# A change to a kernel

A Trainium2 kernel in Tile for eight cores. Each change is traced through the code before it is run; then its result is given, and at the end why.

## The inputs

From the reference program:

~~~python
D_MODEL = 1024
BATCH = 1
SEQ = 128
DEPTH = 2
DEC_BATCH = 1
DEC_SEQ = 128
PAST_LEN = 128
GRID_W = 64
N_HEADS = 4
QK_NOPE = 128
QK_ROPE = 64
V_DIM = 128
Q_LORA = 384
KV_LORA = 256
POOL_W = 512
POOL_GROUPS = 4
POOL_WINDOWS = (2, 4, 8, 16)
POOL_CH = POOL_W // POOL_GROUPS
D_MIX = N_HEADS * V_DIM + POOL_W
D_IN = Q_LORA + KV_LORA + QK_ROPE + POOL_W
D_FF = 2816
N_EXPERTS = 8
TOP_K = 2
D_FF_EXPERT = 3584
N_DENSE = (DEPTH + 1) // 2
N_MOE = DEPTH // 2
ROPE_BASE = 10000.0
EPS = 1e-6
Q_BLOCK = 128
kernel_name = "hymba_mla_pool_prefix_dit_step"
_drawn_inputs = setup_float32
def setup_float32(seed: int = 0) -> dict:
    key = jax.random.key(0)
    ks = iter(jax.random.split(key, 32))
    f32 = jnp.float32
    def nrm(shape, fan_in, mult=1.0):
        return jax.random.normal(next(ks), shape, f32) * (mult * fan_in ** -0.5)
    def gain(shape):
        return 1.0 + 0.02 * jax.random.normal(next(ks), shape, f32)
    return {
        "x_prompt": jax.random.normal(next(ks), (BATCH, SEQ, D_MODEL), f32),
        "x_sample": jax.random.normal(next(ks), (DEC_BATCH, DEC_SEQ, D_MODEL), f32),
        "c": jax.random.normal(next(ks), (DEC_BATCH, D_MODEL), f32),
        "cache_ckv": jax.random.normal(next(ks), (DEC_BATCH, DEPTH, PAST_LEN, KV_LORA), f32),
        "cache_kpe": jax.random.normal(next(ks), (DEC_BATCH, DEPTH, PAST_LEN, QK_ROPE), f32),
        "c_ctx": jax.random.normal(next(ks), (D_MODEL,), f32),
        "norm1_g": gain((DEPTH, D_MODEL)),
        "norm2_g": gain((DEPTH, D_MODEL)),
        "w_ada": nrm((DEPTH, D_MODEL, 6 * D_MODEL), D_MODEL, 0.5),
        "b_ada": 0.02 * jax.random.normal(next(ks), (DEPTH, 6 * D_MODEL), f32),
        "w_in": nrm((DEPTH, D_MODEL, D_IN), D_MODEL),
        "q_norm_g": gain((DEPTH, Q_LORA)),
        "kv_norm_g": gain((DEPTH, KV_LORA)),
        "w_uq": nrm((DEPTH, Q_LORA, N_HEADS * (QK_NOPE + QK_ROPE)), Q_LORA),
        "w_ukv": nrm((DEPTH, KV_LORA, N_HEADS * (QK_NOPE + V_DIM)), KV_LORA),
        "w_pool": nrm((DEPTH, POOL_GROUPS, POOL_CH, POOL_CH), POOL_CH),
        "pool_scale": gain((DEPTH, POOL_W)),
        "w_out": nrm((DEPTH, D_MIX, D_MODEL), D_MIX),
        "ffn_w_gate": nrm((N_DENSE, D_MODEL, D_FF), D_MODEL),
        "ffn_w_up": nrm((N_DENSE, D_MODEL, D_FF), D_MODEL),
        "ffn_w_down": nrm((N_DENSE, D_FF, D_MODEL), D_FF),
        "moe_w_router": nrm((N_MOE, D_MODEL, N_EXPERTS), D_MODEL),
        "moe_w_gate": nrm((N_MOE, N_EXPERTS, D_MODEL, D_FF_EXPERT), D_MODEL),
        "moe_w_up": nrm((N_MOE, N_EXPERTS, D_MODEL, D_FF_EXPERT), D_MODEL),
        "moe_w_down": nrm((N_MOE, N_EXPERTS, D_FF_EXPERT, D_MODEL), D_FF_EXPERT),
        "final_norm_g": gain((D_MODEL,)),
    }
def setup_float32(seed=0):
    import zlib
    import numpy as np
    out = dict(_drawn_inputs(seed))
    spreads = {}
    factors = {'cache_kpe': 3.466,
     'norm1_g': 2.874,
     'norm2_g': 3.145,
     'q_norm_g': 7.433,
     'kv_norm_g': 2.89,
     'pool_scale': 5.742,
     'final_norm_g': 2.796}
    for name, (base, spread) in spreads.items():
        noise = np.random.default_rng([zlib.crc32(name.encode()), seed]).standard_normal(out[name].shape)
        drawn = base * np.exp(spread * noise) if base else spread * noise
        out[name] = __import__('jax').numpy.asarray(drawn.astype(out[name].dtype))
    for name, factor in factors.items():
        out[name] = (out[name] * factor).astype(out[name].dtype)
    return out
def setup_inputs():
    return {k: jnp.asarray(v).astype(jnp.bfloat16) for k, v in setup_float32(0).items()}
~~~

## The kernel

This version passes the check below. Parts that the changes do not touch are left out, as marked.

~~~python
from contextlib import ExitStack
import ml_dtypes
import numpy as np
from concourse import mybir, bass
AF = mybir.ActivationFunctionType
ALU = mybir.AluOpType
AX = mybir.AxisListType
ET = mybir.EngineType
BF = mybir.dt.bfloat16
F32 = mybir.dt.float32
G = [list(range(8))]
# ... lines 12 to 18 stand in the diff
(E_SEL, E_OH, E_NEG, E_OWN, E_TB, E_SC, F_END) = (0, 8, 16, 24, 32, 40, 48)
def _table():
    t = np.zeros((8, 128, E_END), np.float32)
    f = np.zeros((8, 128, F_END), np.float32)
    half = 32
    tok = np.arange(128)
    fr = 10000.0 ** (-np.arange(0, half, 2, dtype=np.float32) / half)
    ar = (tok // 64).astype(np.float32)[:, None] * fr
    ac = (tok % 64).astype(np.float32)[:, None] * fr
# ... lines 28 to 34 left out
    for r in range(8):
# ... lines 36 to 48 left out
        f[r, :, E_SEL:E_SEL + 8] = (i[:, None] % 8 == j[None, :])
# ... lines 50 to 76 left out
def kernel(tc, ins, outs):
    nc = tc.nc
    V, S, GP, PE = nc.vector, nc.scalar, nc.gpsimd, nc.tensor
    SYNC = mybir.DependencyInfo(mybir.DependencyClass.Sync, mybir.DependencyReason.DATA)
    FB = [(0, 128), (128, 128), (256, 96)]
    def load(out, in_, limit=None):
# ... lines 83 to 95 left out
        recent.append((b.ins.name, n))
# ... lines 97 to 102 left out
    with ctx:
        P = ctx.enter_context(tc.sbuf_pool(name="p", bufs=1))
        WK = ctx.enter_context(tc.sbuf_pool(name="wk", bufs=2))
        RG = ctx.enter_context(tc.sbuf_pool(name="ring", bufs=NSLOT))
        PG = ctx.enter_context(tc.psum_pool(name="pg", bufs=3))
        p1 = ctx.enter_context(ExitStack())
        PA = p1.enter_context(tc.psum_pool(name="pa", bufs=1))
        PS = p1.enter_context(tc.psum_pool(name="ps", bufs=2))
        ctx.enter_context(tc.manual_schedule(engines={ET.PE, ET.Activation, ET.DVE, ET.Pool, ET.SP}))
        def T(shape, dt, name):
            return P.tile(list(shape), dt, name=name)
        def pg(dt=F32):
            return PG.tile([128, 512 if dt == F32 else 1024], dt, name="g")
        PSp = [PS]
        def ps(dt=F32, w=512):
            return PSp[0].tile([128, w], dt, name="s")
# ... lines 119 to 124 left out
        sV = (pidV >> 2).with_bounds(min_val=0, max_val=1)
# ... lines 126 to 131 left out
        S.dma_start(out=t16[:], in_=t16d[:, :])
# ... lines 133 to 140 left out
        S.dma_start(out=vt1[0:96, :], in_=ins["b_ada"].rearrange("l (k p) -> (l k) p", p=128))
        S.dma_start(out=vt1[96:112, :], in_=ins["norm1_g"].rearrange("l (k p) -> (l k) p", p=128))
        tab = T([128, E_END], F32, "tab")
        fl = T([128, F_END], F32, "fl")
# ... lines 145 to 147 left out
        nc.sync.dma_start(out=fl[:], in_=fld[bass.ds(pidS, 1), :, :].rearrange("a p f -> p (a f)"))
# ... lines 149 to 152 left out
        GP.dma_start(out=vtb[8:14, :], in_=ins["q_norm_g"].rearrange("l (k p) -> (l k) p", p=128))
        GP.dma_start(out=vtb[14:18, :], in_=ins["kv_norm_g"].rearrange("l (k p) -> (l k) p", p=128))
        GP.dma_start(out=vtb[18:20, :], in_=ins["pool_scale"][:, :])
        GP.dma_start(out=vtb[20:36, :], in_=ins["norm2_g"].rearrange("l (k p) -> (l k) p", p=128))
        GP.dma_start(out=vtb[0:8, :], in_=ins["final_norm_g"][:].rearrange("(k p) -> k p", p=128))
        W = [{} for _ in range(2)]
        def load_in(l):
            w = W[l]
# ... lines 161 to 168 left out
        def load_u(l):
            w = W[l]
            src = ins["w_in"][l].rearrange("(k p) c -> p k c", p=128)
            w["u"] = cut(small, 1024 * l, 8, 128)
            load(w["u"], src[:, :, bass.ds(pid4 * 128 + 704, 128)])
        def load_small(l):
            w = W[l]
            w["uq"] = cut(small, 3072 + 576 * l, 3, 192)
            load(w["uq"], ins["w_uq"][l].rearrange("(k p) c -> p k c", p=128))
            w["ukv"] = cut(small, 4224 + 512 * l, 2, 256)
            load(w["ukv"], ins["w_ukv"][l].rearrange("(k p) c -> p k c", p=128))
# ... lines 180 to 185 left out
        def load_out(l):
            w = W[l]
# ... lines 188 to 191 left out
        wfd = cut(slots[3], 0, 3, 1024)
        wr = T([128, 8], BF, "wr")
        load_in(0)
        def moe_pieces():
            for ci in range(NCH):
                t = slot()
                wg, wu, wd = cut(t, 0, 8, 256), cut(t, 2048, 8, 256), cut(t, 4096, 2, 1024)
                chunks.append((wg, wu, wd))
                f0 = ci * 256
                for d_, nm in ((wg, "moe_w_gate"), (wu, "moe_w_up")):
                    src = ins[nm][0, 0].rearrange("(k p) f -> p k f", p=128)
                    for h_ in range(2):
                        yield d_[:, 4 * h_:4 * h_ + 4, :], src[:, 4 * h_:4 * h_ + 4, f0:f0 + 256]
                src = ins["moe_w_down"][0, 0, f0:f0 + 256].rearrange("(k p) c -> p k c", p=128)
                for h_ in range(2):
                    yield wd[:, h_:h_ + 1, :], src[:, h_:h_ + 1, :]
        chunks = []
        pieces = moe_pieces()
        def moe_load(n, limit=None):
            for _ in range(n):
                nxt = next(pieces, None)
                if nxt is None:
                    return
                load(nxt[0], nxt[1], limit)
        def win1():
            load_small(0)
            load_u(0)
            nc.sync.dma_start(out=tab[:], in_=tabd[bass.ds(pidS, 1), :, :].rearrange("a p f -> p (a f)"))
            for h_ in range(2):
                load(wadaB0[:, 4 * h_:4 * h_ + 4], adas[0][:, 4 * h_:4 * h_ + 4, bass.ds(pidS * 512 + 2048, 512)])
            for h_ in range(4):
                load(wada1[:, 2 * h_:2 * h_ + 2], adas[1][:, 2 * h_:2 * h_ + 2, bass.ds(pidS * 768, 768)])
# ... lines 224 to 227 left out
                load(wfg[:, 4 * h_:4 * h_ + 4], fgs[:, 4 * h_:4 * h_ + 4])
            for h_ in range(4):
                load(wfu[:, 2 * h_:2 * h_ + 2], fus[:, 2 * h_:2 * h_ + 2], TRICKLE)
        def win2():
# ... lines 232 to 254 stand in the diff
        kc = T([128, 8], F32, "kc")
        for i, v_ in enumerate([1024 * EPS, 384 * EPS, 256 * EPS, 0.5 * float(np.log(2.0)), float(np.log(16.0)), 0.0]):
            V.memset(kc[:, i:i + 1], v_)
        K1024, K384, K256, KL2, KL16, K0 = [kc[:, i:i + 1] for i in range(6)]
        wsrc = T([128, 512], BF, "wsrc")
        V.memset(wsrc[:], 0.5)
        ones = T([128, 128], BF, "ones")
# ... lines 262 to 269 stand in the diff
        sgs = [T([128, C], BF, f"sg{i}") for i in range(2)]
# ... lines 271 to 278 stand in the diff
        CS = tab[:, E_CS:E_CS + 128]
        def warm(n):
            for i in range(n):
                PE.matmul(WPS[:], lhsT=wsrc[:, 0:128], rhs=wsrc[:], start=True, stop=True)
        lnt = [0]
        def rpow(dst, src, bias, e, post=K0):
            n = dst.shape[0]
            tmp = WK.tile([128, 256], F32, name="lntmp")
            t_ = tmp[0:n, 0:dst.shape[1]]
            S.activation(t_, src, AF.Ln, bias=bias[0:n])
            S.activation(dst, t_, AF.Exp, bias=post[0:n], scale=e)
        def ag(dst, src, pat, kind="repeat"):
            with tc.collective(replica_groups=G, shared_outs=list(dst), sems=len(dst)) as cc:
                incs = []
                for d, s_, p_, sem in zip(dst, src, pat, cc.sems):
                    kw = {"rearrange": p_} if p_.startswith("A2A") is True else {"repeat": p_}
                    if p_.startswith("A2A"):
                        kw = {"rearrange": p_[4:]}
                    incs.append(cc.remote_dma_broadcast_einops(d, s_, remote_sem=sem, **kw))
                for d, i_, sem in zip(dst, incs, cc.sems):
                    cc.wait_inc(sem, i_, acquire=[d])
        AGP = "R p f -> S p R f"
        ROWS = "R p f -> S (R p) f"
        A2A = "A2A R p S f -> S p R f"
        mod = [T([128, 48, 2], F32, f"mod{l}") for l in range(2)]
        S.preload_act_table_set("silu_and_others")
        warm(4)
        cond = T([128, 2, 8], BF, "cond")
        tp = ps(BF)
        PE.transpose(tp[:, 0:16], vta[:], ident[0:16, 0:16])
        S.activation(cond[:], tp[:, 0:16], AF.Silu)
        S.preload_act_table_set("natural_log_exp_and_others")
        warm(4)
        v1T = T([128, 112], F32, "v1T")
        tp = ps(BF)
        PE.transpose(tp[:, 0:112], vt1[:], ident[0:112, 0:112])
        V.tensor_copy(v1T[:], tp[:, 0:112])
        def ada_pe(w, nb):
            p = ps()
# ... lines 318 to 324 left out
        def add_bias(l, raw, b0, n):
            return V.tensor_tensor(mod[l][:, b0:b0 + n, :], raw.rearrange("p r (b c) -> p (r b) c", c=2),
                            v1T[:, 48 * l + b0:48 * l + b0 + n].unsqueeze(2).to_broadcast([128, n, 2]), ALU.add)
        stA = T([128, 4], F32, "stA")
        rvA = T([128, 8, 4], F32, "rvA")
        ada_mm(wadaA0, 2, stA[:])
        ag([rvA[:]], [stA[:]], [AGP])
        idA = T([128, 2, 128], BF, "idA")
# ... lines 333 to 339 stand in the diff
                    PE.matmul((ACB if h_ else ACA)[:, (k % 4) * 128:(k % 4 + 1) * 128], lhsT=xin[:, s, k * 128:(k + 1) * 128], rhs=idA[:, s, :],
                              start=(s == 0), stop=(s == 1))
            hv = (ACB if h_ else ACA)[:].rearrange("p (a b) -> p a b", a=4)
            b = V.tensor_copy(xT[:, 4 * h_:4 * h_ + 4, :], hv)
            S.activation(sqx[:, 4 * h_:4 * h_ + 4, :], hv, AF.Square)
        window(b, win1)
        xown = T([128, 2, 128], BF, "xown")
        V.tensor_copy(xown[:], xin[:, :, bass.ds(pidV * 128, 128)])
        nps = ps()
        for k in range(8):
            PE.matmul(nps[:, 0:128], lhsT=ones[:], rhs=sqx[:, k, :], start=(k == 0), stop=(k == 7))
        Rb0 = T([128, 128], BF, "Rb0")
        rpow(Rb0[:], nps[:, 0:128], K1024, -0.5)
        tp = ps(BF)
        for s in range(2):
            PE.transpose(tp[:, s * 128:(s + 1) * 128], xown[:, s, :], ident)
        xres = T([128, 2, 128], F32, "xA")
        V.tensor_copy(xres[:], tp[:, 0:256])
        xn = T([128, 8, 128], BF, "o1")
        V.tensor_tensor(xn[:], xT[:], Rb0[:].unsqueeze(1).to_broadcast([128, 8, 128]), ALU.mult)
        vbT = T([128, 36], F32, "vbT")
        tp = ps(BF)
        PE.transpose(tp[:, 0:36], vtb[:], ident[0:36, 0:36])
        V.tensor_copy(vbT[:], tp[:, 0:36])
# ... lines 364 to 372 left out
        V.tensor_scalar(mrow[0:1, 128:256], ones[0:1, :], fl[0:1, E_SC + 4:E_SC + 5], None, ALU.mult)
        si = T([128, C], BF, "si")
        GP.memset(si[:], 0.0)
        GP.memset(si[32:33, :], 1.0)
        def perm(dst, src):
            d = dst.rearrange("p k (a b c) -> p k a b c", a=2, b=2)
            s_ = src.rearrange("p k (a b c) -> p k a b c", a=2, b=2)
            for a in range(2):
                V.tensor_copy(d[:, :, a, 0, :], s_[:, :, a, 1, :])
# ... lines 382 to 400 stand in the diff
            for j in range(2):
                PE.transpose(tp[:, j * 128:(j + 1) * 128], w["cckv"][:, j * 128:(j + 1) * 128], ident)
            PE.transpose(tp[:, 256:384], w["ckpe"][:].rearrange("p a b -> p (a b)"), ident)
            V.tensor_copy(cT[:], tp[:, 0:256])
            V.tensor_copy(kk[:, 128:256], tp[:, 256:384])
            p = ps()
            for j in range(2):
                PE.matmul(p[:, 0:128], lhsT=w["ukv"][:, j, 0:128], rhs=cT[:, j, :], start=(j == 0), stop=(j == 1))
            for j in range(2):
                PE.matmul(p[:, 128:256], lhsT=cT[:, j, :], rhs=w["ukv"][:, j, 128:256], start=(j == 0), stop=(j == 1))
            V.tensor_copy(kT[:, 128:256], p[:, 0:128])
            V.tensor_copy(v[:, 1, :], p[:, 128:256])
# ... lines 413 to 419 stand in the diff
        prep_kr(0)
        warm(5)
        add_bias(0, rvA[:], 0, 16)
        def scale32(l, g, b0, name):
            t = T([128, 8, 2], F32, name)
            V.scalar_tensor_tensor(t[:], mod[l][:, b0:b0 + 8, :], 1.0, g.unsqueeze(2).to_broadcast([128, 8, 2]), ALU.add, ALU.mult)
# ... lines 426 to 428 left out
        V.tensor_scalar(gs1o[:], gs1[:, :, bass.ds(sV, 1)].rearrange("p k a -> p (k a)"), 32.0, None, ALU.mult)
        sh1o = T([128, 8], F32, "sh1o")
        V.tensor_copy(sh1o[:], mod[0][:, 0:8, bass.ds(sV, 1)].rearrange("p k a -> p (k a)"))
        H0 = T([128, 8, 128], BF, "H")
# ... lines 433 to 437 left out
        def mixer(l, H, st, early, mid, mid2, wait_work):
            w = W[l]
            q2t = pg()
            PR = {"kr": ACA[:, 0:128], 3: ACA[:, 128:256], 4: ACA[:, 256:384],
                  0: ACB[:, 0:128], 1: ACB[:, 128:256], 2: q2t[:, 0:128]}
            def shift(b):
                c0 = 640 if b == "kr" else b * 128
                PE.matmul(PR[b], lhsT=st["brow"][0:1, c0:c0 + 128], rhs=st["rinv"], start=False, stop=True)
            def proj(b):
                o = PR[b]
                for k in range(8):
                    lw = w["kr"][:, k, :] if b == "kr" else w["in"][:, k, b * 128:(b + 1) * 128]
                    PE.matmul(o, lhsT=lw, rhs=H[:, k, :], start=(k == 0), stop=(k == 7 and st is None))
                if st is not None:
# ... lines 452 to 455 left out
            kv = ACA[:, 128:384].rearrange("p (a b) -> p a b", a=2)
            q01 = ACB[:, 0:256].rearrange("p (a b) -> p a b", a=2)
            if st is None:
                proj(3)
                proj(4)
                proj("kr")
            else:
                for i, b in enumerate((3, 4, "kr")):
                    for k in range(8):
                        lw = w["kr"][:, k, :] if b == "kr" else w["in"][:, k, b * 128:(b + 1) * 128]
                        PE.matmul(PR[b], lhsT=lw, rhs=H[:, k, :], start=(i == 0 and k == 0), stop=False, skip_group_check=True)
                    if i == 0:
                        st.update(st["make"]())
                for b in (3, 4, "kr"):
                    c0 = 640 if b == "kr" else b * 128
                    PE.matmul(PR[b], lhsT=st["brow"][0:1, c0:c0 + 128], rhs=st["rinv"], start=False, stop=True, skip_group_check=True)
            V.tensor_copy(cT[:, 3:5, :], kv)
            S.activation(sq[:, 3:5, :], kv, AF.Square)
            V.tensor_tensor(ks[:], PR["kr"], CS if st is None else st["CSR"], ALU.mult)
# ... lines 475 to 481 left out
            sp_ = ps()
            for k in range(2):
                PE.matmul(sp_[:, 0:128], lhsT=ones[:], rhs=sq[:, 3 + k, :], start=(k == 0), stop=(k == 1 and st is None))
            if st is not None:
                PE.matmul(sp_[:, 0:128], lhsT=ones[0:1, :], rhs=st["eprow"], start=False, stop=True)
            rkv = T([128, 128], F32, "m_rkv")
            rpow(rkv[:], sp_[:, 0:128], K256 if st is None else K0, -0.5, KL16)
            kp = pg()
            for k in range(2):
                PE.matmul(kp[:, 0:128], lhsT=w["ukvs"][:, k, 0:128], rhs=cT[:, 3 + k, :], start=(k == 0), stop=(k == 1))
            for k in range(2):
                PE.matmul(kp[:, 128:256], lhsT=cT[:, 3 + k, :], rhs=w["ukvs"][:, k, 128:256], start=(k == 0), stop=(k == 1))
# ... lines 494 to 497 left out
            V.tensor_tensor(w["kT"][:, 0:128], kp[:, 0:128], rkv[:], ALU.mult)
            u_ = pg()
            for k in range(8):
                PE.matmul(u_[:, 0:128], lhsT=H[:, k, :], rhs=w["u"][:, k, :], start=(k == 0), stop=(k == 7))
            u = T([128, 128], BF, "m_u")
            qp = pg()
            for b in range(2):
                for k in range(3):
                    PE.matmul(qp[:, b * 128:(b + 1) * 128], lhsT=w["uqs"][:, k, b * 128:(b + 1) * 128],
                              rhs=cT[:, k, :], start=(k == 0), stop=(k == 2))
            S.copy(w["kk"][:, 0:128], kp[:, 256:384])
            qr = T([128, 128], BF, "m_qr")
            qn = T([128, 128], BF, "m_qn")
            S.copy(qn[:], qp[:, 0:128])
            V.tensor_tensor(qr[:], qp[:, 128:256], CS, ALU.mult)
            if st is None:
                V.tensor_copy(u[:], u_[:, 0:128])
            else:
                V.tensor_scalar(u[:], u_[:, 0:128], st["rtok"], None, ALU.mult)
# ... lines 517 to 521 left out
            rpow(rs[:], sp_[:, 128:130], K384 if st is None else st["lnb"], -0.5, KL2)
            sc = pg()
            PE.matmul(sc[:, 0:256], lhsT=ones[0:1, :], rhs=mrow[:], start=True, stop=False)
            PE.matmul(sc[:, 0:256], lhsT=qn[:], rhs=w["kT"][:], start=False, stop=False)
            PE.matmul(sc[:, 0:256], lhsT=qr[:], rhs=w["kk"][:], start=False, stop=True)
            u2 = ps()
# ... lines 528 to 537 left out
            S.activation(w["v"][:, 0, :], kp[:, 128:256], AF.Copy, scale=rs[:, 1:2])
            S.activation(mix[:, 1, :], u2[:, 128:256], AF.Copy, scale=psc[l])
# ... lines 540 to 545 left out
            pt = ps(BF)
            for j in range(2):
                PE.transpose(pt[:, j * 128:(j + 1) * 128], pn[:, j * 128:(j + 1) * 128], ident)
            pT = T([128, 256], BF, "m_pT")
            V.tensor_copy(pT[:], pt[:, 0:256])
            op = pg()
# ... lines 552 to 558 stand in the diff
                V.scalar_tensor_tensor(cn[:, k, :], rkv[:], kg[l][:, k:k + 1], cT[:, 3 + k, :], ALU.mult, ALU.mult)
            tp = ps(BF)
            for k in range(2):
                PE.transpose(tp[:, k * 128:(k + 1) * 128], cn[:, k, :], ident)
            PE.transpose(tp[:, 256:320], w["kk"][0:64, 0:128], ident[0:64, 0:64])
            oc = T([128, 320], BF, f"oc{l}")
            V.tensor_copy(oc[:], tp[:, 0:320])
            w["oc"] = oc
            wait_work()
            ma = mixa[:].rearrange("p (s h) (j t) -> p s h j t", s=2, j=2)
            yp = pg()
            yv = yp[:, 0:256].rearrange("p (s t) -> p s t", s=2)
# ... lines 571 to 576 left out
            return yp
# ... lines 578 to 587 left out
        def fold_base(gs, base):
            xg_ = T([128, 2, 128], F32, "xgs")
            for s in range(2):
                GP.tensor_scalar(xg_[:, s, :], base[:, s, :], gs[:, s:s + 1], None, ALU.mult)
            return xg_
        def residual(dst, yp, base, g):
            for s in range(2):
                V.scalar_tensor_tensor(dst[:, s, :], yp[:, s * 128:(s + 1) * 128], g[:, s:s + 1], base[:, s, :], ALU.mult, ALU.add)
        def stat_row(x):
            sq = T([128, 256], BF, "srsq")
            S.activation(sq[:], x[:].rearrange("p a b -> p (a b)"), AF.Square)
            p = ps()
            PE.matmul(p[0:1, 0:256], lhsT=ones[:, 0:1], rhs=sq[:], start=True, stop=True)
            r = T([1, 256], F32, "srrow")
            S.copy(r[:], p[0:1, 0:256])
# ... lines 603 to 606 left out
        mmB = {}
        def mid0():
            mmB["p"] = ada_pe(wadaB0, 4)
# ... lines 610 to 616 stand in the diff
                for k in range(8):
                    PE.matmul(p[0:cn, n * i_:n * i_ + n], lhsT=lw(k), rhs=sh(k), start=(k == 0), stop=(k == 7))
            t = T([128, 32], BF, "brt")
            V.memset(t[:], 0.0)
            nb = len(blocks)
            V.tensor_copy(t[:, 0:n * nb], p[:, 0:n * nb])
            tp = ps(BF, 1024)
            for i_, (lw, c0, cn) in enumerate(blocks):
                PE.transpose(tp[0:n, c0:c0 + cn], t[0:cn, n * i_:n * i_ + n], ident[0:cn, 0:cn])
            tot = blocks[-1][1] + blocks[-1][2]
            V.tensor_copy(dst, tp[0:n, 0:tot])
        st1 = T([128, 12], F32, "st1")
        rv1 = T([128, 8, 12], F32, "rv1")
        def wait0():
            add_bias(0, rvB[:], 16, 32)
            cx["g1"] = own_pair(mod[0][:, bass.ds(pidV + 16, 1), :], "g1o0")
            gs2 = scale32(0, n2[0], 32, "gs2_0")
            cx["g2"] = own_pair(mod[0][:, bass.ds(pidV + 40, 1), :], "g2o0")
            cx["f"] = prep_fold("f0", cx["g1"], gs2[:, bass.ds(pidV, 1), :].rearrange("p a c -> p (a c)"), xres, 32.0)
            cx["xg"] = fold_base(cx["f"][0], xres)
            V.tensor_copy(YX[:, :, 256:258], mod[0][:, 24:32, :])
            ada_mm(wada1, 6, st1[:])
            ag([rv1[:]], [st1[:]], [AGP])
        yp = mixer(0, H0, None, lambda: prep_small(0), mid0, mid02, wait0)
        Y = T([128, 2, 128], BF, "Y")
        residual(Y, yp, cx["xg"], cx["f"][1])
# ... lines 643 to 653 stand in the diff
                for k in range(8):
                    b = PE.matmul(t_[0:fn, 0:258], lhsT=wf[:, k, f0:f0 + fn], rhs=YX[:, k, :], start=(k == 0), stop=(k == 7))
                    if fi == 0 and bi == 0 and k == 0:
# ... lines 657 to 663 stand in the diff
            um = WK.tile([128, 256], F32, name="um")
            bb = WK.tile([128, 4], F32, name="bb")
            V.tensor_tensor(gm[0:fn], gp[0:fn, 0:256], Rb[0:fn], ALU.mult)
            V.tensor_copy(bb[0:fn, 0:2], gp[0:fn, 256:258])
            V.tensor_tensor(um[0:fn], upp[0:fn, 0:256], Rb[0:fn], ALU.mult)
            V.tensor_copy(bb[0:fn, 2:4], upp[0:fn, 256:258])
# ... lines 670 to 690 stand in the diff
        g2ob = own_pair(mod[1][:, bass.ds(pidV + 40, 1), :], "g2o1")
        sh2o = own_pair(mod[1][:, bass.ds(pidV + 24, 1), :], "sh2o")
        f1 = prep_fold("f1", cx["g2"], gs1b[:, bass.ds(pidV, 1), :].rearrange("p a c -> p (a c)"), x1, 32.0)
        f2 = prep_fold("f2", g1ob, gs2b[:, bass.ds(pidV, 1), :].rearrange("p a c -> p (a c)"), None, 32.0)
        fgo = T([128, 2], F32, "fgo")
        V.tensor_scalar(fgo[:], fg[:, bass.ds(pidV, 1)].to_broadcast([128, 2]), 32.0, None, ALU.mult)
# ... lines 697 to 710 stand in the diff
                b = PE.matmul(p[:, 0:256], lhsT=ident, rhs=t[:, r, :], start=(r == 0), stop=(r == 7))
                if f is not None and r == 0:
                    window(b, f)
            return p
# ... lines 715 to 736 stand in the diff
            R1 = T([128, 129], F32, "R1")
            rpow(R1[:], p[:, 0:129], K1024, -0.5)
            eprow = T([1, 128], BF, "eprow")
            V.tensor_scalar(eprow[:], p[0:1, 0:128], 1024 * EPS, 256 * EPS / 1024, ALU.add, ALU.mult)
            lnb = T([128, 1], F32, "lnb")
            V.tensor_scalar(lnb[:], p[:, 128:129], 1024 * EPS, 384 * EPS / 1024, ALU.add, ALU.mult)
            CSR = T([128, 128], F32, "CSR")
# ... lines 744 to 768 stand in the diff
        PE.matmul(lgp[0:8, 256:258], lhsT=wrf[:], rhs=sh2o[:], start=True, stop=True)
# ... lines 770 to 776 stand in the diff
            PE.transpose(tp[:, s * 128:(s + 1) * 128], Yh[:, s, :], identf[:])
# ... lines 778 to 787 stand in the diff
        for s in range(2):
            PE.matmul(p[:, 16 + s * 8:24 + s * 8], lhsT=LA[:, 256 + s:257 + s].to_broadcast([64, 128]), rhs=selb32[0:64], start=True, stop=True)
        for s in range(2):
            b = PE.matmul(p[:, s * 8:s * 8 + 8], lhsT=LA[:, s * 128:(s + 1) * 128], rhs=selb32[0:64], start=True, stop=True)
        for s in range(2):
            PE.matmul(p[:, 32 + s:33 + s], lhsT=RA[:, s * 128:(s + 1) * 128], rhs=onesf[:, 0:1], start=True, stop=True)
# ... lines 794 to 796 left out
        S.preload_act_table_set("silu_and_others")
        lb = T([128, 2, 2, 8], F32, "lb")
        lbp = p[:, 16:32].rearrange("p (s e) -> p s e", s=2)
        for i, o_ in enumerate((E_NEG, E_OWN)):
            V.tensor_tensor(lb[:, i], lbp, fl[:, o_:o_ + 8].unsqueeze(1).to_broadcast([128, 2, 8]), ALU.add)
# ... lines 802 to 809 left out
        for s in range(2):
            V.scalar_tensor_tensor(junk[:], lg[:, 0, s, :], mo[:, 1, s:s + 1], fl[:, E_TB:E_TB + 8], ALU.subtract, ALU.is_ge, accum_out=cntb[:, s:s + 1])
        selb = T([128, 2], BF, "selb")
        V.tensor_scalar(selb[:], cntb[:], 1.5, None, ALU.is_lt)
        p = ps()
# ... lines 815 to 822 left out
        n0 = T([1, 1], F32, "n0")
        off = T([128, 2], F32, "off")
        V.tensor_scalar(off[:], selb[:], -1e4, 1e4, ALU.mult, ALU.add)
# ... lines 826 to 833 stand in the diff
        for s in range(2):
            V.tensor_scalar(Sb[:, s, :], iota[:], pos[:, s:s + 1], None, ALU.is_equal)
        dv = T([128, 4], F32, "dv")
        GP.tensor_tensor(dv[:, 0:2], mo[:, 1, :], mo[:, 0, :], ALU.subtract)
        S.activation(dv[:, 2:4], dv[:, 0:2], AF.Tanh, scale=0.5)
        regs = {}
        for nm, e in (("pe", PE), ("act", S), ("dve", V)):
            n_ = e.value_load(cnt[0:1, 0:1], min_val=1, max_val=C)
            r0, r1 = e.shape_register(4), e.shape_register(5)
            e.move_shape([r0, r1], [[(1, n_)], [(1, n_), (C, 4)]])
            regs[nm] = (r0, r1)
# ... lines 845 to 862 stand in the diff
        gsl = T([128, 2], F32, "gsl")
        def slot_maps():
            tp = ps(BF)
            for j in range(2):
                for s in range(2):
                    PE.transpose(tp[:, j * 256 + s * 128:j * 256 + (s + 1) * 128], Sb[:, s, j * 128:(j + 1) * 128], ident)
            V.tensor_copy(ST[:], tp[:, 0:512].rearrange("p (a b) -> p a b", a=2))
            p = ps()
            for j in range(2):
                for s in range(2):
# ... lines 873 to 882 stand in the diff
            for b in range(2):
                fi = 2 * ci + b
                t_ = pg()
# ... lines 886 to 892 stand in the diff
                S.activation(dyn(uu[:], "act"), dyn(t_[:, C:2 * C], "act"), AF.Copy)
                V.tensor_tensor(hh[:], sg[:], uu[:], ALU.mult)
                hs[fi] = (hh, wd[:, b, :])
                if fi:
# ... lines 897 to 917 stand in the diff
                    S.activation(ys[:, j, 0:512], tpf[:, 0:512], AF.Copy, scale=gsl[:, j:j + 1])
        for dp in range(4):
            t_ = pg()
            for d in range(2):
                k = 2 * dp + d
# ... lines 923 to 930 stand in the diff
        tp = pg(BF)
        for s in range(2):
            PE.transpose(tp[:, s * 128:(s + 1) * 128], Zb[:, s, :], ident)
        x3 = T([128, 2, 128], F32, "xA")
        residual(x3, yp, x1b, g2ob)
        Zt = T([128, 256], BF, "Zt")
        S.copy(Zt[:], tp[:, 0:256])
        sq = T([128, 2, 128], BF, "sq3")
        S.activation(sq[:], x3[:], AF.Square)
        p = pg()
        for s in range(2):
# ... lines 942 to 948 stand in the diff
        V.tensor_reduce(rr[:], SA[:].rearrange("p r s -> p s r"), AX.X, ALU.add)
        r3 = T([128, 2], F32, "r3")
        rpow(r3[:], rr[:], K1024, -0.5)
        o = T([128, 8, 128], BF, "o0")
        V.tensor_scalar(o[:], ZA[:, :, 0:128], r3[:, 0:1], None, ALU.mult)
        S.dma_start(out=outs[0][0], in_=o[:].rearrange("p a b -> p (a b)"))
        o = T([128, 8, 128], BF, "o1")
        V.tensor_scalar(o[:], ZA[:, :, 128:256], r3[:, 1:2], None, ALU.mult)
        nc.sync.dma_start(out=outs[1][0], in_=o[:].rearrange("p a b -> p (a b)"))
~~~

## The check

Each version is built for the chip and then run in the instruction-level simulator with its race detector on. The run must end, and the outputs must be finite and agree with the reference within bounds. A version can fail by a data race, a semaphore race, a deadlock, NaN or inf, wrong values, a read of memory that it has not written, or a refusal by the build. The simulator fills memory that was never written with NaN and refuses most reads of bytes that still belong to an earlier tile. Tile gives a tile its slot at its first write; tiles of one tag take their slots in the order in which the code first writes them, while other ready work may be reordered; a deadlock over slots is found when the kernel is built.

## Change 1, to the kernel above

~~~diff
--- before.py
+++ after.py
@@ -12,7 +12,7 @@
 EPS = 1e-6
 C = 256
 NCH = 14
-NSLOT = 8
+NSLOT = 11
 HEAD = 1.3e6
 TRICKLE = 0.8e6
 (E_CS, E_INV, E_BAND, E_END) = (0, 128, 256, 384)
@@ -232,23 +232,23 @@
             for i_ in range(2):
                 load(wfd[:, i_, :], ins["ffn_w_down"][0, i_ * 128:(i_ + 1) * 128])
             load(wfd[0:96, 2, :], ins["ffn_w_down"][0, 256:352])
-            moe_load(4, TRICKLE)
+            moe_load(8, TRICKLE)
         def win3():
             load_small(1)
             load_in(1)
             load_u(1)
-            moe_load(4)
+            moe_load(8)
             moe_load(4, TRICKLE)
         def win4():
             load_out(1)
             load(wr[:], ins["moe_w_router"][0])
-            moe_load(2)
+            moe_load(4)
             moe_load(4, TRICKLE)
         def win5():
-            moe_load(10)
-            moe_load(4, TRICKLE)
+            moe_load(14)
+            moe_load(6, TRICKLE)
         def win6():
-            moe_load(3)
+            moe_load(4)
             moe_load(4, TRICKLE)
         def win7():
             moe_load(100)
@@ -262,8 +262,9 @@
         V.memset(ones[:], 1.0)
         x15 = T([128, 1], BF, "x15")
         V.memset(x15[:], 1.5)
-        onesf = T([8, 128], F32, "onesf")
-        V.memset(onesf[:], 1.0)
+        onesF = T([128, 128], F32, "onesF")
+        V.memset(onesF[:], 1.0)
+        onesf = onesF[0:8, :]
         ACA = PA.tile([128, 512], F32, name="aca")
         ACB = PA.tile([128, 512], F32, name="acb")
         WPS = PA.tile([128, 512], F32, name="wps")
@@ -271,8 +272,6 @@
         us = [T([128, C], BF, f"us{i}") for i in range(2)]
         for t_ in sgs + us:
             GP.memset(t_[:], 0.0)
-        yT = T([128, 8, C], BF, "yT")
-        GP.memset(yT[:], 0.0)
         iota = T([128, C], F32, "iota")
         GP.iota(iota[:], [[1, C]], base=0, channel_multiplier=0, allow_small_or_imprecise_dtypes=True)
         ident, ff, up = t16[:, 0:128], t16[:, 128:256], t16[:, 256:384]
@@ -333,7 +332,7 @@
         for s in range(2):
             V.tensor_scalar(idA[:, s, :], ident, fl[:, E_SC + s:E_SC + s + 1], None, ALU.mult)
         xT = T([128, 8, 128], BF, "o0")
-        sqx = T([128, 8, 128], BF, "xsc")
+        sqx = T([128, 8, 128], BF, "H")
         for h_ in range(2):
             for k in range(4 * h_, 4 * h_ + 4):
                 for s in range(2):
@@ -382,19 +381,19 @@
                 V.tensor_copy(d[:, :, a, 1, :], s_[:, :, a, 0, :])
         def prep_small(l):
             w = W[l]
-            uq = T([128, 3, 256], BF, f"uqs{l}")
+            uq = T([128, 3, 256], BF, "m_uqs")
             for k in range(3):
                 V.tensor_scalar(uq[:, k, 0:192], w["uq"][:, k, :], qg[l][:, k:k + 1], None, ALU.mult)
             perm(uq[:, :, 192:256], uq[:, :, 128:192])
             w["uqs"] = uq
-            ukv = T([128, 2, 256], BF, f"ukvs{l}")
+            ukv = T([128, 2, 256], BF, "m_ukvs")
             for k in range(2):
                 V.tensor_scalar(ukv[:, k, 0:128], w["ukv"][:, k, 0:128], kg[l][:, k:k + 1], None, ALU.mult)
                 V.tensor_scalar(ukv[:, k, 128:256], w["ukv"][:, k, 128:256], kg[l][:, k:k + 1], float(np.sqrt(192.0)), ALU.mult, ALU.mult)
             w["ukvs"] = ukv
-            kT = T([128, 256], BF, f"kT{l}")
-            kk = T([128, 256], BF, f"kk{l}")
-            v = T([128, 2, 128], BF, f"v{l}")
+            kT = T([128, 256], BF, "m_kT")
+            kk = T([128, 256], BF, "m_kk")
+            v = T([128, 2, 128], BF, "m_v")
             cT = T([128, 2, 128], BF, "m_ccT")
             V.tensor_copy(w["ckpe"][:, 1, :], w["ckpe"][:, 0, :])
             tp = ps(BF)
@@ -413,7 +412,7 @@
             w["kT"], w["kk"], w["v"] = kT, kk, v
         def prep_kr(l):
             w = W[l]
-            kr = T([128, 8, 128], BF, f"kr{l}")
+            kr = T([128, 8, 128], BF, "m_kr")
             V.tensor_copy(kr[:, :, 0:64], w["kpe"])
             perm(kr[:, :, 64:128], w["kpe"])
             w["kr"] = kr
@@ -552,7 +551,7 @@
             for j in range(2):
                 PE.matmul(op[:, 0:128], lhsT=w["v"][:, j, :], rhs=pT[:, j * 128:(j + 1) * 128], start=(j == 0), stop=(j == 1))
             V.tensor_copy(mix[:, 0, :], op[:, 0:128])
-            mixa = T([128, 8, 256], BF, "m_mixa")
+            mixa = T([128, 8, 256], BF, "bigA")
             ag([mixa[:]], [mix[:].rearrange("p a b -> p (a b)")], [AGP])
             cn = T([128, 2, 128], BF, "m_cn")
             for k in range(2):
@@ -610,7 +609,9 @@
         def mid02():
             V.tensor_copy(stB[:], mmB["p"][:, 0:8])
             ag([rvB[:]], [stB[:]], [AGP])
-        YX = T([128, 8, 258], BF, "YX")
+        RAF = T([128, 256], F32, "RAf")
+        GP.memset(RAF[:], 0.0)
+        YX = T([128, 2064], BF, "bigC")[:].rearrange("p (a b) -> p a b", a=8)
         def bias_rows(dst, blocks, sh, n):
             p = ps()
             for i_, (lw, c0, cn) in enumerate(blocks):
@@ -643,11 +644,16 @@
         x1 = T([128, 2, 128], F32, "x1")
         residual(x1, yp, xres, cx["g1"])
         row = stat_row(x1)
-        RA = T([8, 256], F32, "RA")
-        ag([YX[:, :, 0:256], RA[:]], [Y[:].rearrange("p a b -> p (a b)"), row[:]], [AGP, ROWS])
-        warm(4)
+        RA = RAF
+        ag([YX[:, :, 0:256], RA[0:8, :]], [Y[:].rearrange("p a b -> p (a b)"), row[:]], [AGP, ROWS])
+        warm(6)
         Rb = T([128, 256], F32, "Rb2")
         hid = T([128, 3, 256], BF, "hid")
+        sh1b = T([128, 8], BF, "sh1b")
+        def fill0():
+            add_bias(1, rv1[:], 0, 48)
+            V.tensor_copy(sh1b[:], mod[1][:, 0:8, bass.ds(sV, 1)].rearrange("p k a -> p (k a)"))
+        fill = [fill0, lambda: prep_kr(1)]
         for fi, (f0, fn) in enumerate(FB):
             gp, upp = pg(), pg()
             for (t_, wf, bi) in ((gp, wfg, 0), (upp, wfu, 1)):
@@ -657,7 +663,7 @@
                         window(b, win3)
                 if fi == 0 and bi == 0:
                     p = ps()
-                    PE.matmul(p[:, 0:256], lhsT=onesf[:], rhs=RA[:], start=True, stop=True)
+                    PE.matmul(p[:, 0:256], lhsT=onesF[:], rhs=RA[:], start=True, stop=True)
                     rpow(Rb[:], p[:, 0:256], K1024, -0.5)
                     S.preload_act_table_set("silu_and_others")
             gm = WK.tile([128, 256], F32, name="gm")
@@ -670,21 +676,31 @@
             for s in range(2):
                 cs = slice(s * 128, (s + 1) * 128)
                 S.activation(gm[0:fn, cs], gm[0:fn, cs], AF.Silu, bias=bb[0:fn, s:s + 1])
+            if fi < 2:
+                fill[fi]()
             for s in range(2):
                 cs = slice(s * 128, (s + 1) * 128)
                 V.scalar_tensor_tensor(hid[0:fn, fi, cs], um[0:fn, cs], bb[0:fn, 2 + s:3 + s], gm[0:fn, cs], ALU.add, ALU.mult)
-        fp = T([128, 8, 256], BF, "part")
+        fp = T([128, 8, 256], BF, "bigA")
+        outp = [ACA, ACB, pg(), pg()]
+        def fdown(dp, fis):
+            for d in range(2):
+                for fi in fis:
+                    fn = FB[fi][1]
+                    PE.matmul(outp[dp][:, d * 256:(d + 1) * 256], lhsT=wfd[0:fn, fi, (2 * dp + d) * 128:(2 * dp + d + 1) * 128],
+                              rhs=hid[0:fn, fi, :], start=(fi == 0 and d == 0), stop=(fi == 2), skip_group_check=True)
+        for dp in range(3):
+            fdown(dp, (0, 1))
         for dp in range(4):
-            t_ = pg()
-            for d in range(2):
-                for fi, (f0, fn) in enumerate(FB):
-                    PE.matmul(t_[:, d * 256:(d + 1) * 256], lhsT=wfd[0:fn, fi, (2 * dp + d) * 128:(2 * dp + d + 1) * 128],
-                              rhs=hid[0:fn, fi, :], start=(fi == 0), stop=(fi == 2))
-            (V.tensor_copy if dp % 2 else S.copy)(fp[:, 2 * dp:2 * dp + 2, :], t_[:].rearrange("p (a b) -> p a b", a=2))
+            fdown(dp, (2,) if dp < 3 else (0, 1, 2))
+            (V.tensor_copy if dp % 2 else S.copy)(fp[:, 2 * dp:2 * dp + 2, :], outp[dp][:].rearrange("p (a b) -> p a b", a=2))
         S.preload_act_table_set("natural_log_exp_and_others")
-        fr = T([128, 8, 256], BF, "a2ar")
+        fr = T([128, 8, 256], BF, "bigB")
         ag([fr[:]], [fp[:]], [A2A])
-        add_bias(1, rv1[:], 0, 48)
+        brow = T([1, 768], BF, "brow")
+        blocks = [(lambda k, c=c: W[1]["in"][:, k, c * 128:(c + 1) * 128], c * 128, 128) for c in range(5)]
+        blocks.append((lambda k: W[1]["kr"][:, k, :], 640, 128))
+        bias_rows(brow[:], blocks, lambda k: sh1b[:, k:k + 1], 1)
         gs1b = scale32(1, n1[1], 8, "gs1_1")
         g1ob = own_pair(mod[1][:, bass.ds(pidV + 16, 1), :], "g1o1")
         gs2b = scale32(1, n2[1], 32, "gs2_1")
@@ -697,14 +713,15 @@
         f3g = T([128, 2], F32, "f3g")
         V.tensor_tensor(f3g[:], fgo[:], g2ob[:], ALU.mult)
         xg1 = fold_base(f1[0], x1)
-        prep_kr(1)
-        sh1b = T([128, 8], BF, "sh1b")
-        V.tensor_copy(sh1b[:], mod[1][:, 0:8, bass.ds(sV, 1)].rearrange("p k a -> p (k a)"))
-        brow = T([1, 768], BF, "brow")
-        blocks = [(lambda k, c=c: W[1]["in"][:, k, c * 128:(c + 1) * 128], c * 128, 128) for c in range(5)]
-        blocks.append((lambda k: W[1]["kr"][:, k, :], 640, 128))
-        warm(2)
-        bias_rows(brow[:], blocks, lambda k: sh1b[:, k:k + 1], 1)
+        wrf = T([128, 8], F32, "wrf")
+        sh2r = T([128, 8, 128], BF, "o1")
+        GP.memset(sh2r[:], 0.0)
+        sh2b = T([128, 8, 64], BF, "sh2b")
+        GP.memset(sh2b[:], 0.0)
+        V.tensor_tensor(sh2b[:, :, 0:1], mod[1][:, 24:32, 0:1], mod[1][:, 24:32, 1:2], ALU.subtract)
+        V.tensor_copy(sh2b[:, :, 32:33], mod[1][:, 24:32, 1:2])
+        identf = T([128, 128], F32, "identf")
+        selb32 = fl[:, E_SEL:E_SEL + 8]
         def sum8(t, f=None):
             p = pg()
             for r in range(8):
@@ -715,22 +732,26 @@
         yp = sum8(fr, win4)
         Y = T([128, 2, 128], BF, "Y")
         residual(Y, yp, xg1, f1[1])
-        Yd = T([128, 8, 128], BF, "Yd")
+        Yd = T([128, 8, 128], BF, "o0")
         V.tensor_copy(Yd[:].rearrange("p (s h) t -> p s h t", s=2), Y[:].unsqueeze(2).to_broadcast([128, 2, 4, 128]))
         x2 = T([128, 2, 128], F32, "xA")
         residual(x2, yp, x1, cx["g2"])
         row = stat_row(x2)
         H1 = T([128, 8, 128], BF, "H")
-        RA1 = T([8, 256], F32, "RA")
-        ag([H1[:], RA1[:]], [Yd[:], row[:]], [A2A, ROWS])
+        RA1 = T([128, 256], F32, "RAf")[0:8, :]
+        ag([H1[:], RA1], [Yd[:], row[:]], [A2A, ROWS])
         prep_small(1)
+        tp = ps(BF, 1024)
+        for k in range(8):
+            PE.transpose(tp[0:64, k * 128:(k + 1) * 128], sh2b[:, k, :], ident)
+        V.tensor_copy(sh2r[0:64], tp[0:64, 0:1024].rearrange("p (a b) -> p a b", a=8))
         warm(3)
         window(PE.matmul(WPS[:, 0:128], lhsT=H1[:, 0, :], rhs=ident, start=True, stop=True), win5)
         def make():
             RAo = T([8, 128], F32, "RAo")
             V.tensor_copy(RAo[:], RA1[:, bass.ds(sV * 128, 128)])
             p = ps()
-            PE.matmul(p[:, 0:128], lhsT=onesf[:], rhs=RAo[:], start=True, stop=True)
+            PE.matmul(p[:, 0:128], lhsT=onesf, rhs=RAo[:], start=True, stop=True)
             PE.matmul(p[:, 128:129], lhsT=RAo[:], rhs=onesf[:, 0:1], start=True, stop=True)
             rinv1 = T([1, 128], BF, "rinv1")
             rpow(rinv1[:], p[0:1, 0:128], K1024, 0.5)
@@ -744,25 +765,13 @@
             V.tensor_tensor(CSR[:], R1[:, 0:128], CS, ALU.mult)
             return dict(rinv=rinv1[:], CSR=CSR[:], rtok=R1[:, 128:129], eprow=eprow[:], lnb=lnb[:])
         st = dict(brow=brow, make=make)
-        wrf = T([128, 8], F32, "wrf")
-        sh2r = T([128, 8, 128], BF, "sh2r")
-        GP.memset(sh2r[:], 0.0)
-        sh2b = T([128, 8, 64], BF, "sh2b")
-        GP.memset(sh2b[:], 0.0)
-        identf = T([128, 128], F32, "identf")
-        selb32 = fl[:, E_SEL:E_SEL + 8]
-        def wait1():
+        def early1():
             V.tensor_copy(wrf[:], wr[:])
             V.tensor_copy(identf[:], ident)
-            V.tensor_tensor(sh2b[:, :, 0:1], mod[1][:, 24:32, 0:1], mod[1][:, 24:32, 1:2], ALU.subtract)
-            V.tensor_copy(sh2b[:, :, 32:33], mod[1][:, 24:32, 1:2])
+        def wait1():
             cx["xg2"] = fold_base(f2[0], x2)
-            tp = ps(BF, 1024)
-            for k in range(8):
-                PE.transpose(tp[0:64, k * 128:(k + 1) * 128], sh2b[:, k, :], ident)
-            V.tensor_copy(sh2r[0:64], tp[0:64, 0:1024].rearrange("p (a b) -> p a b", a=8))
-            warm(2)
-        yp = mixer(1, H1, st, lambda: None, lambda: None, lambda: None, wait1)
+            warm(3)
+        yp = mixer(1, H1, st, early1, lambda: None, lambda: None, wait1)
         Yh = T([128, 2, 128], F32, "Yh")
         residual(Yh, yp, cx["xg2"], f2[1])
         lgp = ps()
@@ -770,7 +779,7 @@
         PE.matmul(lgp[0:8, 0:256], lhsT=wrf[:], rhs=Yh[:].rearrange("p a b -> p (a b)"), start=True, stop=True)
         lgs = T([8, 258], F32, "lgs")
         S.copy(lgs[:], lgp[0:8, 0:258])
-        x1b = T([128, 2, 128], F32, "x1b")
+        x1b = T([128, 2, 128], F32, "x1")
         residual(x1b, yp, x2, g1ob)
         tp = ps()
         for s in range(2):
@@ -778,10 +787,10 @@
         row = stat_row(x1b)
         Yt = T([128, 2, 128], BF, "Y")
         V.tensor_copy(Yt[:], tp[:, 0:256].rearrange("p (a b) -> p a b", a=2))
-        YTA = T([128, 8, 256], BF, "YA")
-        RA = T([8, 256], F32, "RA")
+        YTA = T([128, 8, 256], BF, "bigB")
+        RA = T([128, 256], F32, "RAf")[0:8, :]
         LA = T([64, 258], F32, "LA")
-        ag([LA[:], RA[:], YTA[:]], [lgs[:], row[:], Yt[:].rearrange("p a b -> p (a b)")], [ROWS, ROWS, AGP])
+        ag([LA[:], RA, YTA[:]], [lgs[:], row[:], Yt[:].rearrange("p a b -> p (a b)")], [ROWS, ROWS, AGP])
         xg3 = fold_base(fgo, x1b)
         warm(4)
         p = ps()
@@ -826,8 +835,8 @@
         V.tensor_copy(n0[:], p[0:1, 3:4])
         pos = T([128, 2], F32, "pos")
         V.tensor_tensor(pos[:], off[:], p[:, 0:2], ALU.add)
-        Sr = T([128, 2, C], BF, "Sr")
-        Sb = T([128, 2, C], BF, "Sb")
+        Sr = WK.tile([128, 2, C], BF, name="gm")
+        Sb = WK.tile([128, 2, C], BF, name="um")
         for s in range(2):
             V.tensor_scalar(Sr[:, s, :], iota[:], pos[:, s:s + 1], rt6[:, s:s + 1], ALU.is_equal, ALU.mult)
         V.tensor_scalar(si[0:1, :], iota[0:1, :], n0[:, 0:1], None, ALU.is_lt)
@@ -845,18 +854,19 @@
         p1.close()
         PY = ctx.enter_context(tc.psum_pool(name="py", bufs=1, reuse_waits="tile"))
         PSp[0] = ctx.enter_context(tc.psum_pool(name="ps2", bufs=1, reuse_waits="tile"))
-        YAC = PY.tile([128, 8, C], F32, name="yac")
+        yac = [PY.tile([128, 4, C], F32, name=f"yac{i}") for i in range(2)]
         def dyn(ap, e, i=0):
             return ap.shape_from_register(regs[e][i])
-        xg = T([128, 8, C], BF, "xg")
+        xg = [T([128, 8, 128], BF, n_)[:].rearrange("p (a b) c -> p a (b c)", b=2) for n_ in ("o0", "H")]
         for k in range(8):
+            o_ = yac[k // 4][:, k % 4, :]
             for s in range(2):
-                PE.matmul(dyn(YAC[:, k, :], "pe"), lhsT=YTA[:, k, s * 128:(s + 1) * 128], rhs=dyn(Sr[:, s, :], "pe"), start=(s == 0), stop=False)
-            PE.matmul(dyn(YAC[:, k, :], "pe"), lhsT=sh2r[:, k, :], rhs=dyn(si[:], "pe"), start=False, stop=True)
+                PE.matmul(dyn(o_, "pe"), lhsT=YTA[:, k, s * 128:(s + 1) * 128], rhs=dyn(Sr[:, s, :], "pe"), start=(s == 0), stop=False)
+            PE.matmul(dyn(o_, "pe"), lhsT=sh2r[:, k, :], rhs=dyn(si[:], "pe"), start=False, stop=True)
             if k == 3:
-                S.activation(dyn(xg[:, 0:4, :], "act", 1), dyn(YAC[:, 0:4, :], "act", 1), AF.Copy)
+                S.activation(dyn(xg[0], "act", 1), dyn(yac[0][:], "act", 1), AF.Copy)
             if k == 7:
-                V.tensor_copy(dyn(xg[:, 4:8, :], "dve", 1), dyn(YAC[:, 4:8, :], "dve", 1))
+                V.tensor_copy(dyn(xg[1], "dve", 1), dyn(yac[1][:], "dve", 1))
         gtb = T([128, 2], BF, "gtb")
         GP.tensor_scalar(gtb[:], dv[:, 2:4], 0.5, 0.5, ALU.mult, ALU.add)
         ST = T([128, 2, 256], BF, "ST")
@@ -873,10 +883,11 @@
                     PE.matmul(p[:, j:j + 1], lhsT=Sb[:, s, j * 128:(j + 1) * 128], rhs=gtb[:, s:s + 1], start=(s == 0), stop=(s == 1))
             V.tensor_copy(gsl[:], p[:, 0:2])
         hs = {}
+        yT = [T([128, 8, 128], BF, n_)[:].rearrange("p (a b) c -> p a (b c)", b=2) for n_ in ("m_kr", "o1")]
         def down(fi):
             hh, wd = hs.pop(fi)
             for d in range(8):
-                PE.matmul(dyn(YAC[:, d, :], "pe"), lhsT=wd[:, d * 128:(d + 1) * 128], rhs=dyn(hh[:], "pe"),
+                PE.matmul(dyn(yac[d // 4][:, d % 4, :], "pe"), lhsT=wd[:, d * 128:(d + 1) * 128], rhs=dyn(hh[:], "pe"),
                           start=(fi == 0 and d % 2 == 0), stop=(fi == 2 * NCH - 1), skip_group_check=True)
         for ci in range(NCH):
             wg, wu, wd = chunks[ci]
@@ -886,7 +897,7 @@
                 for h_, w_ in ((0, wg), (1, wu)):
                     for k in range(8):
                         PE.matmul(dyn(t_[:, h_ * C:(h_ + 1) * C], "pe"), lhsT=w_[:, k, b * 128:(b + 1) * 128],
-                                  rhs=dyn(xg[:, k, :], "pe"), start=(k == 0), stop=(k == 7))
+                                  rhs=dyn(xg[k // 4][:, k % 4, :], "pe"), start=(k == 0), stop=(k == 7))
                 sg, uu = sgs[fi % 2], us[fi % 2]
                 S.activation(dyn(sg[:], "act"), dyn(t_[:, 0:C], "act"), AF.Silu)
                 hh = WK.tile([128, C], BF, name="hh")
@@ -897,21 +908,23 @@
                     down(fi - 1)
             if ci == 1:
                 slot_maps()
+            if ci == 2:
+                for t_ in yT:
+                    GP.memset(t_, 0.0)
             if ci == 3:
                 for l in range(2):
                     GP.dma_start(out=outs[2][0, l], in_=W[l]["oc"][:, 0:256])
                     GP.dma_start(out=outs[3][0, l], in_=W[l]["oc"][:, 256:320])
         down(2 * NCH - 1)
-        S.preload_act_table_set("natural_log_exp_and_others")
-        S.activation(dyn(yT[:, 0:4, :], "act", 1), dyn(YAC[:, 0:4, :], "act", 1), AF.Copy)
-        V.tensor_copy(dyn(yT[:, 4:8, :], "dve", 1), dyn(YAC[:, 4:8, :], "dve", 1))
-        ys = T([128, 2, 1024], BF, "ys")
-        ypart = T([128, 8, 256], BF, "part")
+        S.activation(dyn(yT[0], "act", 1), dyn(yac[0][:], "act", 1), AF.Copy)
+        V.tensor_copy(dyn(yT[1], "dve", 1), dyn(yac[1][:], "dve", 1))
+        ys = T([128, 8, 256], BF, "bigB")[:].rearrange("p (j a) b -> p j (a b)", j=2)
+        ypart = T([128, 8, 256], BF, "bigA")
         for j in range(2):
             for hf in range(2):
                 tpf = pg(BF)
                 for d in range(4):
-                    PE.transpose(tpf[:, d * 128:(d + 1) * 128], yT[:, 4 * hf + d, j * 128:(j + 1) * 128], ident)
+                    PE.transpose(tpf[:, d * 128:(d + 1) * 128], yT[hf][:, d, j * 128:(j + 1) * 128], ident)
                 if hf:
                     V.tensor_scalar(ys[:, j, 512:1024], tpf[:, 0:512], gsl[:, j:j + 1], None, ALU.mult)
                 else:
@@ -923,8 +936,9 @@
                 for j in range(2):
                     PE.matmul(t_[:, d * 256:(d + 1) * 256], lhsT=ys[:, j, k * 128:(k + 1) * 128], rhs=ST[:, j, :], start=(j == 0), stop=(j == 1))
             (V.tensor_copy if dp % 2 else S.copy)(ypart[:, 2 * dp:2 * dp + 2, :], t_[:].rearrange("p (a b) -> p a b", a=2))
-        yr = T([128, 8, 256], BF, "a2ar")
-        ag([yr[:]], [ypart[:]], [A2A])
+        yr = T([128, 2064], BF, "bigC")[:, 0:2048].rearrange("p (a b) -> p a b", a=8)
+        ag([yr], [ypart[:]], [A2A])
+        S.preload_act_table_set("natural_log_exp_and_others")
         yp = sum8(yr)
         Zb = T([128, 2, 128], BF, "Y")
         residual(Zb, yp, xg3, f3g)
@@ -942,7 +956,7 @@
             PE.matmul(p[:, s:s + 1], lhsT=sq[:, s, :], rhs=ones[:, 0:1], start=True, stop=True)
         sc_ = T([128, 2], F32, "sc3")
         V.tensor_copy(sc_[:], p[:, 0:2])
-        ZA = T([128, 8, 256], BF, "YA")
+        ZA = T([128, 8, 256], BF, "bigB")
         SA = T([128, 8, 2], F32, "SA")
         ag([ZA[:], SA[:]], [Zt[:], sc_[:]], [AGP, AGP])
         rr = T([128, 2], F32, "rr")
~~~

### Trace

1. Hunks in order.
 - `NSLOT` 8 to 11 (pool "ring").
 - `moe_load` counts raised in win2 to win6.
 - `onesf` becomes rows 0:8 of `onesF` [128,128].
 - The early `yT` and its memset go.
 - `sqx` moves to tag "H".
 - `uqs`, `ukvs`, `kT`, `kk`, `v`, `kr` share one "m_*" tag for both layers.
 - `mixa` moves to "bigA"; `RAF` [128,256] is zeroed; `YX` becomes a view of "bigC".
 - The FFN takes `RA = RAF`, a K=128 sum, `fill`, and `fdown` into ACA, ACB and two "g" tiles.
 - `fr` moves to "bigB"; `bias_rows`, `sh2b` and `sh2r` move up.
 - `Yd` goes to "o0", `x1b` to "x1", `YTA` to "bigB", and `Sr`/`Sb` to the WK tags "gm"/"um".
 - `YAC` splits into two tiles; `xg` and `yT` become views of "o0"/"H" and "m_kr"/"o1".
 - `ys`, `ypart`, `yr` and `ZA` go to the big tags, and one table preload moves.

2. Space. A chunk's cuts end at 4096 + 2·1024 = 6144 bf16, or 12,288 B, so three slots add 36,864 B if that is the slot size. Removed: `yT`, `xg`, `ys`, "part" and "a2ar" at 4096 each (20,480); "xsc", one `kr`, `Yd`, `sh2r`, `Sr`+`Sb` at 2048 each (10,240); one `uqs` 1536; one `ukvs` 1024; one each of `kT`, `kk`, `v` 1536; `x1b` 1024. That is 35,840 B. Growth is about 1 KiB. The total depends on lines left out, so it cannot be formed.

3. Ring depth. A chunk has 2+2+2 = 6 pieces; 14 chunks make 84. Old running counts were 4, 12, 18, 32, 39: chunks opened 1, 2, 3, 6, 7. New ones are 8, 20, 28, 48, 56: chunks 2, 4, 5, 8, 10. The excess is +1, +2, +2, +2, +3, never above the three added slots. Could a load block the queue in front of `load_in(1)`? Ahead of it in win2 only one more chunk is opened, and three more slots exist. Where `load_in` puts its data is not printed.

4. Is `RAF` fully written before the K=128 sum? `GP.memset(RAF[:], 0.0)` fills all 128 rows; the collective fills `RA[0:8, :]`. `lhsT=onesF[:], rhs=RA[:]` then adds eight statistics and 120 zeros. The memset is traced before the collective that names the overlapping rows, so Tile sees write after write. `RA1` and the later `RA` are new tiles of tag "RAf", written and read only on rows 0:8, with `onesf` of eight rows. No unwritten row is reached.

5. `fill`. At fi=0 `fill0` reads `rv1`, gathered in `wait0`, and writes `mod[1]` and `sh1b`. At fi=1 `prep_kr(1)` reads `w["kpe"]`; `load_small(1)` and `load_in(1)` are traced by `window(b, win3)` at the first FFN matmul, so the entry exists as it did for layer 0. DVE now stalls there for that DMA. Would the DMA need a later DVE instruction? Its window hangs on the fi=0 matmul, already past. Destinations are hidden; nothing printed makes a cycle. Old `kr` in "m_kr" was last read by mixer 0's projections, complete before `Y` exists.

6. `fdown`, by hand. dp=0, d=0, fi=0: start=True clears the whole bank's bits on all four quadrants, writing ACA columns 0:256; fi=1 adds. d=1, fi=0: start=False onto columns 256:512, whose bits are clear, so it overwrites; fi=1 adds. The later fi=2 pass adds to both. This is the idiom the Trainium skill's PSUM page allows: one first-flag matmul per bank, disjoint columns. dp=3 runs 0,1,2 for d=0, then for d=1: same result. fi=2 uses 96 rows on both operands.

7. "g" slots: three. gp0, upp0, gp1, upp1, gp2, upp2, then outp[2], outp[3]. With gp2 and upp2 live, outp[2] needs the slot of an fi=1 tile, freed by the `gm`/`um`/`bb` reads. outp[3] comes after `fdown(0..2,(2,))`, which need `hid[:,2]`, hence after gp2 and upp2 were read. PE never waits on a DVE instruction that waits on PE work behind it. ACA and ACB were last read in mixer 0 and are copied out before mixer 1 starts.

8. Moved small work. `bias_rows` reads `sh1b` and `W[1]["kr"]` from step 5: written. `sh2b` reads `mod[1][:, 24:32]` after `fill0`, after its own memset. `sh2r` gets a full memset in "o1" (old `xn`, finished), then rows 0:64. `early1` writes `wrf` and `identf` before the router matmul and the `identf` transposes; `wr` was loaded in win4.

9. Big tags in writing order. bigA: mixa0, fp, mixa1, ypart. bigB: fr, YTA, ys, ZA. bigC: YX, yr. Each predecessor's readers precede the successor: `fr` is consumed by `sum8` before YTA; YTA by the gather before `ys`; `ys` by the scatter matmuls before ZA. `fp` and `Yd` are also DMA sources; could a peer's write land in bigA while `fp` is still being sent? Reuse waits for release by all accessors, the send included. `yr` is columns 0:2048 seen as [8,256], fully gathered before `sum8`.

10. Views. [128,8,128] with a=4, b=2 becomes [128,4,256] contiguous, so the register shape `[(1,n),(C,4)]` with step 256 fits. `xg[0]` in "o0" follows `Yd`; `xg[1]` in "H" follows H1. Columns beyond n are never read, since every `xg` read is `dyn`. `sqx` in "H" is read by the `nps` matmuls before `H0` is written.

11. `yT` is read in full by the transposes: are columns past n written? `GP.memset(t_, 0.0)` at ci=2 covers both views, before the `dyn` copies after the last `down`. `sh2r` in "o1" was last read in the gather, `kr` in mixer 1. The final `o` in "o1" comes after.

12. PSUM afterwards: `yac` 2×4096 B = 4 banks, PG 3, ps2 1: eight. `down` starts on even d: d=0,2 in yac[0] and d=4,6 in yac[1], each the first use of its bank. The odd d finds clear bits.

13. `Sr`, `Sb`: [2,256] bf16 = 1024 B, equal to the fp32 `gm`/`um` slots, which are free after the FFN. `x1b` takes "x1" after `x2` and `xg1` consumed `x1`. The table preload only moves; the Trainium skill's ScalarE page has Copy in every set.

14. Weighed: no fault follows from the printed lines. The riskiest new access is the full read of the late-zeroed `yT`, closed by the memset at ci=2; next is the earlier DVE wait in `prep_kr(1)`, whose load is already windowed. The forecast is a pass, with hidden placement of loads and the SBUF total as residual risk.

Verdict before the run: it passes the check (chance of passing: 81 in 100).

### Result

The version passed the check.

## Why change 1 passed

A near version read memory that it had not written, or went out of bounds:

~~~text
concourse.bass_interp.WorkerFailure: Worker process crashed during simulation: 1 (exit code 1), 2 (exit code 1), 4 (exit code 1), 5 (exit code 1), 6 (exit code 1), 7 (exit code 1), 8 (exit code 1)
Worker 1 raised RuntimeError: Attempt to read data for sbuf tensor RAf_662 (id: 98) accessed memory that's potentially conflicting with
- RAf_335 (line 113, id: 56)
(The other workers' errors are in this exception's `raised`, and on stderr.)
~~~

From that version to this one:

~~~diff
--- before.py
+++ after.py
@@ -610,5 +610,6 @@
             V.tensor_copy(stB[:], mmB["p"][:, 0:8])
             ag([rvB[:]], [stB[:]], [AGP])
-        GP.memset(T([128, 256], F32, "RAf")[:], 0.0)
+        RAF = T([128, 256], F32, "RAf")
+        GP.memset(RAF[:], 0.0)
         YX = T([128, 2064], BF, "bigC")[:].rearrange("p (a b) -> p a b", a=8)
         def bias_rows(dst, blocks, sh, n):
@@ -644,5 +645,5 @@
         residual(x1, yp, xres, cx["g1"])
         row = stat_row(x1)
-        RA = T([128, 256], F32, "RAf")
+        RA = RAF
         ag([YX[:, :, 0:256], RA[0:8, :]], [Y[:].rearrange("p a b -> p (a b)"), row[:]], [AGP, ROWS])
         warm(6)
~~~

The place most easily broken is the K=128 statistics sum, `PE.matmul(p[:, 0:256], lhsT=onesF[:], rhs=RA[:], start=True, stop=True)`. It reads all 128 rows, while the collective fills only `RA[0:8, :]`. Rows 8 to 127 are valid only if the zeros were written into the same tile that is read. `RAF = T([128, 256], F32, "RAf")`, `GP.memset(RAF[:], 0.0)` and `RA = RAF` make it one tile.

The near version called `T(...)` twice: the memset filled one anonymous tile, and `RA` was a second tile of the same tag. With `bufs=1` both take the same slot, so the address matches, but ownership does not pass for bytes the new tile never wrote. Its message names this: reading `RAf_662` "accessed memory that's potentially conflicting with" `RAf_335`. The message does not name the reading instruction; likely it is this matmul, the printed read that reaches beyond rows 0:8.

The deciding rule comes from the checker: it refuses most reads of bytes that still belong to an earlier tile, and it refused this one. The later "RAf" tiles are sliced `[0:8, :]` and read only there, so the new tiles are safe.

On a chip. No chip run of this version is shown, and a pass in the simulator leaves that open.

The trace in hindsight. The forecast was right. Step 4 decided it: it asked whether all 128 rows were written and closed that with the memset of `RAF`, though it did not say that tile identity, `RA = RAF`, carries the zeros. Step 14 ranked the late-zeroed `yT` as riskiest; the near version's failure was at `RAF`.



Steps 2, 3 and 5 left the SBUF total and load destinations open; the pass settles them for build and simulator.

To carry over. When a matmul's contraction is widened over rows that only a memset fills, check that the memset and the read use one tile object; with `bufs=1` a second tile of the same tag shares the slot but not the written bytes.
